# A change to a kernel

A Trainium2 kernel in raw Bass. Each change is traced through the code before it is run; then its result is given, and at the end why.

## The inputs

From the reference program:

~~~python
D_MODEL = 1024
BATCH = 1
SEQ = 512
DEPTH = 1
N_HEADS = 8
HEAD_DIM = 64
N_KV_GROUPS = 2
HEADS_PER_GROUP = N_HEADS // N_KV_GROUPS
ATTN_WIDTH = N_HEADS * HEAD_DIM
KV_WIDTH = N_KV_GROUPS * HEAD_DIM
CMP_BLOCK = 32
CMP_STRIDE = 16
CMP_HIDDEN = 128
SEL_BLOCK = 64
SEL_TOP = 16
WINDOW = 512
Q_CHUNK = 64
FORCE_BONUS = 1.0e4
NEG_INF = -1.0e30
CONV_CH = 512
CONV_WIDTH = 31
FFN_DIM = 2816
FFN_CONV_WIDTH = 3
NORM_EPS = 1e-6
IN_SIZES = (ATTN_WIDTH, KV_WIDTH, KV_WIDTH, KV_WIDTH, KV_WIDTH, KV_WIDTH, KV_WIDTH,
            3 * N_HEADS, 2 * CONV_CH, 2 * D_MODEL)
N_IN = sum(IN_SIZES)
DEPTH_2 = 2
GRID_W = 64
Q_BLOCK = 128
EPS = 1e-6
ROPE_THETA = 10000.0
A_HEADS = 8
A_KV_HEADS = 2
A_GROUPS = A_HEADS // A_KV_HEADS
A_Q = A_HEADS * HEAD_DIM
A_KV = A_KV_HEADS * HEAD_DIM
A_OUT = A_Q
B_HEADS = 8
B_NOPE = 64
B_ROPE = 32
B_V = 64
B_Q_LORA = 256
B_KV_LORA = 128
B_OUT = B_HEADS * B_V
C_HEADS = 16
C_KV_HEADS = 4
C_GROUPS = C_HEADS // C_KV_HEADS
WINDOW_2 = 128
def setup_inputs(seed=0):
    out = dict(first_inputs(seed))
    for name, value in second_inputs(seed + 1).items():
        if name != "x":
            out[name + "_2"] = value
    return out
def setup_inputs(seed=0):
    import zlib
    import numpy as np
    out = dict(_drawn_inputs(seed))
    spreads = {}
    factors = {'cmp_pe_k': 8.0,
     'cmp_pe_v': 2.926,
     'conv_dw_b': 3.756,
     'conv_ln_g': 2.813,
     'conv_ln_b': 7.92,
     'ffn_dw_b': 4.115,
     'norm_w_2': 8.0,
     'ada_b_2': 4.52,
     'a_q_norm_2': 8.0,
     'a_k_norm_2': 8.0,
     'b_q_lora_norm_2': 8.0,
     'b_kv_lora_norm_2': 8.0,
     'b_w_uq_2': 3.18,
     'b_w_uk_2': 3.374,
     'c_sink_2': 8.0,
     'final_norm_2': 2.842}
    for name, (base, spread) in spreads.items():
        noise = np.random.default_rng([zlib.crc32(name.encode()), seed]).standard_normal(out[name].shape)
        drawn = base * np.exp(spread * noise) if base else spread * noise
        out[name] = __import__('jax').numpy.asarray(drawn.astype(out[name].dtype))
    for name, factor in factors.items():
        out[name] = (out[name] * factor).astype(out[name].dtype)
    return out
~~~

## The kernel

This version passes the check below. Parts that the changes do not touch are left out, as marked.

~~~python
from contextlib import ExitStack
import numpy as np
import concourse.bass as bass
from concourse import mybir
F32 = mybir.dt.float32
F32R = mybir.dt.float32r
I32 = mybir.dt.int32
ACT = mybir.ActivationFunctionType
ALU = mybir.AluOpType
AX_X = mybir.AxisListType.X
P = 128
T = 512
TT = T // P
D = 1024
DC = D // P
EPS = 1e-6
NEG = -1.0e30
HEADS = 8
HD = 64
# ... lines 20 to 65 left out
PREP_V = (12, 13, 14, 15)
# ... lines 67 to 75 left out
    return a, a + 4
def c_slope(h):
# ... lines 78 to 83 stand in the diff
    return (i - 20) // 2 if 20 <= i < 36 and i % 2 == 0 else None
def ada_late(i):
    j = ADA_UP + i - DC
    return range(j, j + 1) if j < 6 * DC else ()
class Signal:
    def __init__(self, sem, name, known, found):
        self.sem, self.name, self.known, self.found, self.n = sem, name, known, found, 0
    def up(self, key, by=1):
        self.n += by
        self.found[(self.name, key)] = self.n
        return self.sem, by
    def at(self, key):
        return self.sem, self.known.get((self.name, key), 1)
class Banks:
    def __init__(self, tiles, signals, known, found):
        self.tiles, self.signals, self.known, self.found = tiles, signals, known, found
        self.last, self.turn = {}, {}
    def take(self, pe, pool, key):
        n = self.turn.get(pool, 0)
        self.turn[pool] = n + 1
        b = pool[n % len(pool)]
        if b in self.last:
            name, step = self.known.get(("freed", self.last[b]), ("sq_ready", "x"))
            pe.wait_ge(*self.signals[name].at(step))
        self.last[b] = key
        self.found[("bank", key)] = b
        return self.tiles[b]
    def of(self, key):
        return self.tiles[self.known.get(("bank", key), 0)]
    def freed(self, key, signal, step):
        self.found[("freed", key)] = (signal.name, step)
# ... lines 115 to 121 left out
def program(nc, d, out, known):
    found = {}
    ctx = ExitStack()
    with ctx:
# ... lines 126 to 128 left out
        def signal(name):
            signals[name] = Signal(ctx.enter_context(nc.semaphore(name)), name, known, found)
            return signals[name]
        bank = Banks([ctx.enter_context(nc.psum_tensor(f"bank{b}", [P, 512], F32)) for b in range(8)],
                     signals, known, found)
# ... lines 134 to 150 left out
        ident, ones = sb("ident", [P]), sb("ones", [2])
        cols = sb("cols", [NCOLS])
        stat = sb("stat", [24, 16])
        nmax, rsum, rinv = sb("nmax", [192]), sb("rsum", [192]), sb("rinv", [192])
        XB, AB = DC * T, 18048
# ... lines 156 to 166 left out
        def area(n, at=None):
            if at is not None:
# ... lines 169 to 184 left out
        w2k, w2v = area(HD), area(HD)
# ... lines 186 to 212 left out
        ada = area(2 * D).rearrange("p (s n) -> p s n", s=2)
        cact = area(D)
        spread2 = area(T)
        sqt = sb("sqt", [2, T])
# ... lines 217 to 223 stand in the diff
        area(NR, 0)
        ev = area(TT * P).rearrange("p (t n) -> p t n", t=TT)
# ... lines 226 to 235 left out
        sq_sum["o"] = abp[:, 0, 0, :]
# ... lines 237 to 252 left out
        sq_sum["z"] = p3.rearrange("p s h n -> p (s h n)")[:, 0:T]
# ... lines 254 to 266 left out
        pe_did = signal("pe_did")
# ... lines 268 to 270 left out
        sq_ready = signal("sq_ready")
        act_did = signal("act_did")
# ... lines 273 to 275 left out
        dve_did = signal("dve_did")
# ... lines 277 to 288 left out
        def ab_scale(p, half, qt, n=1):
# ... lines 290 to 305 left out
        def _(pe):
            mm = nc.tensor.matmul
# ... lines 308 to 311 left out
            def unit(name, i, src=h_parts, first=None, inline=True, pool=WIDE):
# ... lines 313 to 315 left out
                def piece(k):
# ... lines 317 to 322 left out
                    hi, lo = src(k)
                    for part, (w, x) in enumerate(((whi, hi), (whi, lo), (wlo, hi))):
                        m = mm(b[:, :], w[:, s, k * P:(k + 1) * P], x,
# ... lines 326 to 332 left out
            def turn_unit(name, i, src):
                pe.wait_ge(*act_did.at((name, i, "copy")))
                b = bank.take(pe, TR, (name, i, "T"))
                for tt in range(TT):
                    m = nc.tensor.transpose(b[:, tt * P:(tt + 1) * P], src[:, tt * P:(tt + 1) * P], ident[:, :])
                m.then_inc(*pe_did.up((name, i, "T")))
            def sums(name, c, n, src=None, ready=None, pool=TR):
                pe.wait_ge(*(ready(c) if ready else sq_ready.at((name, c))))
                if c == 0:
                    bank.take(pe, pool, (name, "sum"))
                b = bank.tiles[found[("bank", (name, "sum"))]]
                x = src[:, c, :] if src is not None else sqt[:, known.get(("sqslot", (name, c)), 0), :]
                for tt in range(TT):
                    m = mm(b[:, tt:tt + 1], x[:, tt * P:(tt + 1) * P], ones[:, 0:1],
                           start=(c == 0 and tt == 0), stop=(c == n - 1), skip_group_check=True)
                m.then_inc(*pe_did.up((name, "sum", c)))
# ... lines 349 to 361 stand in the diff
                for tt in range(TT):
                    m = mm(b[:, tt * P:(tt + 1) * P], stat[:, c0, at + tt:at + tt + 1].to_broadcast([P, P]),
                           ident[:, :], start=True, stop=True)
                m.then_inc(*pe_did.up((name, "spread")))
            def norm(name, c0=0):
                stats(name, DC)
                spread(name, c0)
            def n_scores(s):
# ... lines 370 to 376 left out
                for part, (q, k) in enumerate(((i, 8 + b), (4 + i, 8 + b), (i, 10 + b))):
                    for half in range(2):
                        rows = slice(64 * half, 64 * half + 64)
                        m = mm(banks[half][:, 0:L], qkr[rows, q, qt * P:(qt + 1) * P], qkr[rows, k, 0:L],
# ... lines 381 to 391 left out
            def n_values(s):
# ... lines 393 to 396 left out
                b = bank.tiles[found[("bank", ("O", "N", s // TT))]]
                for kt in range(qt + 1):
                    for half in range(2):
                        m = mm(b[64 * half:64 * half + 64, qt * P:(qt + 1) * P],
                               vtok[:, kt, br * P + half * HD:br * P + half * HD + HD],
                               npt[:, s % 2, half, kt * P:(kt + 1) * P], start=(kt == 0), stop=(kt == qt),
                               skip_group_check=True)
                m.then_inc(*pv_done.up(("N", s)))
            def n_spread(p):
                pe.wait_ge(*dve_did.at(("N", "rinv", p)))
                b = bank.take(pe, C_R, ("N", "R", p))
                for qt in range(TT):
                    for half in range(2):
                        x = n_col(p, half, qt)
                        m = mm(b[64 * half:64 * half + 64, qt * P:(qt + 1) * P],
# ... lines 412 to 505 left out
            for i in range(DC):
                u = UNIT[("y", i)]
                pe.wait_ge(w_split.sem, u + 1)
                for half, pool in ((0, SC), (1, OB)):
# ... lines 510 to 513 left out
                    for k in range(4):
                        kk = 4 * half + k
                        for part, (w, x) in enumerate(((whi, yhi(kk)), (whi, ylo(kk)), (wlo, yhi(kk)))):
                            m = mm(b[:, :], w[:, u % WS, kk * P:(kk + 1) * P], x,
# ... lines 518 to 521 left out
            for i in range(2 * FC):
                part = unit("up", i, src=y_parts, first=(lambda k: dve_did.at(("n2lo", k))) if i == 0 else None,
                            inline=False, pool=UP)
                for k in range(DC):
                    part(k)
                    if (i, k) == (0, 3):
                        sums_once("n2")
                    if (i, k) == (2, 3):
                        spread("n2", 0)
            def down_block(i, n):
# ... lines 532 to 534 left out
                for part, (w, x) in enumerate(((whi, hi), (whi, lo), (wlo, hi))):
                    m = mm(b[:, :], w[:, u % WS, n * P:(n + 1) * P], x,
# ... lines 537 to 547 left out
                    m = down_block(i, n)
                if i < LATE:
                    m.then_inc(*unit_done.up(u))
# ... lines 551 to 560 stand in the diff
                    m = down_block(i, n)
                    if n == DC - 1:
                        m.then_inc(*unit_done.up(UNIT[("down", i)]))
                    elif i == FC - 1:
# ... lines 565 to 568 left out
            def head_sums(c):
                pe.wait_ge(*sq_ready.at(("qk", c)))
                if c == 0:
                    bank.take(pe, TR, ("qk", "sum"))
                b = bank.tiles[found[("bank", ("qk", "sum"))]]
                for tt in range(TT):
                    m = mm(b[:, tt * 10 + 2 * c:tt * 10 + 2 * c + 2],
                           sqt[:, known.get(("sqslot", ("qk", c)), 0), tt * P:(tt + 1) * P], sel2[:, :],
                           start=(c == 0 and tt == 0), stop=(c == 4), skip_group_check=True)
                m.then_inc(*pe_did.up(("qk", "sum", c)))
# ... lines 579 to 593 left out
            pe.wait_ge(*dve_did.at(("qk", "stat")))
            b = bank.take(pe, TR, ("qk", "spread"))
            for tt in range(TT):
                for g in range(2):
                    at = EY + tt * 10 + 8 + g
                    m = mm(b[g * HD:(g + 1) * HD, tt * P:(tt + 1) * P], statf[:, at:at + 1].to_broadcast([P, HD]),
                           ident[:, :], start=True, stop=True)
            m.then_inc(*pe_did.up(("qk", "spread")))
# ... lines 602 to 628 left out
            def ab_values(s):
# ... lines 630 to 633 left out
                b = bank.tiles[found[("bank", ("O", "AB", p))]]
                for kt in range(TT):
                    for half in range(2):
                        v = ev[:, kt, half * HD:half * HD + HD] if p < 4 \
                            else vB[:, kt, (2 * p - 8 + half) * HD:(2 * p - 7 + half) * HD]
                        m = mm(b[64 * half:64 * half + 64, qt * P:(qt + 1) * P], v,
                               abt[:, s % 2, half, kt * P:(kt + 1) * P], start=(kt == 0), stop=(kt == TT - 1),
                               skip_group_check=True)
# ... lines 642 to 651 left out
            def values_b(tt):
# ... lines 653 to 655 left out
                mm(b[:, :], eckv[:, tt * P:(tt + 1) * P], uv, start=True, stop=True)\
                    .then_inc(*pe_did.up(("vB", tt)))
# ... lines 658 to 732 left out
            def c_values(i):
# ... lines 734 to 741 left out
                for kt in (qt - 1,) if qt < TT - 1 else (qt - 1, qt):
                    q0 = max(kt - 1, 0)
                    nq = min(kt + 1, TT - 1) - q0 + 1
                    for half in range(2):
                        g = p // 4 * 2 + half
                        m = mm(b[64 * half:64 * half + 64, q0 * P:(q0 + nq) * P], ov[:, kt, g * HD:(g + 1) * HD],
                               pt_c(p, half, kt, q0 - kt + 1, nq), start=(kt == 0), stop=(kt == TT - 1),
                               skip_group_check=True)
# ... lines 750 to 781 left out
        def _(pool):
            g = nc.gpsimd
            g.memset(ident[:, :], 0.0).then_inc(*pool_did.up("ident0"))
            g.memset(ones[:, :], 1.0).then_inc(*pool_did.up("ones"))
# ... lines 786 to 792 left out
            def split(turn, s):
                pool.wait_ge(landed[s].sem, turn * 16 + 16)
                g.tensor_tensor(whi[:, s, 0:2], raw[:, s, 0:2], ones[:, :], ALU.mult)
                g.tensor_scalar(whi[:, s, 2:D], raw[:, s, 2:D], 1.0, 1.0, ALU.mult, ALU.mult)\
# ... lines 797 to 808 left out
        def _(sp):
# ... lines 810 to 812 left out
            def load(turn, s, wait):
# ... lines 814 to 816 left out
                src = d["w"][bass.ds(u, 1)] if wait else d["w"][u:u + 1]
                sp.dma_start(raw[:, s, :], src.rearrange("a p n -> (a p) n")).then_inc(landed[s].sem, 16)
# ... lines 819 to 830 left out
        def _(act):
            A = nc.scalar.activation
            sqn = [0]
            def square(name, c, src, ready, scale=1.0):
                s = sqn[0] % 2
# ... lines 836 to 842 stand in the diff
                sqn[0] += 1
                if ready is not None:
# ... lines 845 to 850 stand in the diff
                    if shift is None:
                        A(hhi[:, c, :], hs[:, c % 2, :], ACT.Copy).then_inc(*act_did.up((name, "hhi", c)))
# ... lines 853 to 855 left out
            for c in range(DC):
                square("n1", c, xT[:, c, :], xload[c].at(0))
            act.wait_ge(*xload[DC - 1].at(0))
            act.dma_start(w1k, d["w1"][0].rearrange("p (j m) -> p j m", m=P)).then_inc(*w1load.up(("w1", 0), 16))
            act.dma_start(w2k, d["w2"][0]).then_inc(*tables_load.up("w2k", 16))
# ... lines 861 to 866 stand in the diff
            for c in range(CC):
                act.wait_ge(*unit_done.at(UNIT[("conv", 2 * c + 1)]))
                if c >= 2:
                    act.wait_ge(*dve_did.at(("z", c - 2)))
                A(hs[:, c % 2, :], bank.of(("conv", 2 * c + 1))[:, :], ACT.Tanh, scale=0.5)\
                    .then_inc(*act_did.up(("convgate", c)))
                bank.freed(("conv", 2 * c + 1), act_did, ("convgate", c))
            def q_evac(i):
                act.wait_ge(*unit_done.at(UNIT[("q", i)]))
                A(qkr[:, i, :], bank.of(("q", i))[:, :], ACT.Copy, scale=col("qsn", i))\
# ... lines 877 to 883 left out
            for i in range(4):
                if i == 2:
                    act.wait_ge(*dve_did.at("cubic"))
                    A(gel[:, 0, 256:256 + 4 * NCP], gel[:, 0, 128:128 + 4 * NCP], ACT.Tanh,
                      scale=0.7978845608028654).then_inc(*act_did.up("gelu"))
# ... lines 889 to 901 left out
                else:
                    A(gate3, turned[:, :, 0:24], ACT.Tanh, scale=0.5).then_inc(*act_did.up(("tok", j)))
# ... lines 904 to 906 left out
            def n_exp(s):
                i, b, qt = n_steps[s]
                L = (qt + 1) * P
                for half in range(2):
                    x = n_col(s // TT, half, qt)
                    act.wait_ge(*sm_ready.at(("N", s, half)))
                    A(np_[:, s % 3, half, 0:L], np_[:, s % 3, half, 0:L], ACT.Exp, bias=nmax[:, x:x + 1], scale=-1.0,
# ... lines 914 to 968 left out
            def gb_evac(i):
                act.wait_ge(*unit_done.at(UNIT[("gb", i)]))
                A(gbt[:, i, :], bank.of(("gb", i))[:, :], ACT.Tanh, scale=0.5).then_inc(*act_did.up(("gb", i)))
                bank.freed(("gb", i), act_did, ("gb", i))
            for i in range(DC):
# ... lines 974 to 977 left out
                if i == 5:
                    for c in range(CC):
# ... lines 980 to 985 left out
                        A(hs[:, c % 2, :], cacc[:, c, :], ACT.Tanh, scale=0.5).then_inc(*act_did.up(("zt", c)))
                if i == 6:
                    for c in range(CC):
                        act.wait_ge(*dve_did.at(("zs", c)))
                        A(yhi(4 + c), cacc[:, c, :], ACT.Copy, scale=0.5).then_inc(*act_did.up(("zhi", c)))
            for i in range(DC):
                act.wait_ge(*dve_did.at(("mg", i)))
                A(hhi[:, i, :], merged[:, i, :], ACT.Copy, scale=0.5).then_inc(*act_did.up(("mhi", i)))
# ... lines 994 to 997 left out
            for i in range(DC):
                square("n2", i, xT[:, i, :], dve_did.at(("x1", i)))
                A(yhi(i), xT[:, i, :], ACT.Copy, scale=col("n2g", i)).then_inc(*act_did.up(("n2hi", i)))
            act.wait_ge(*c_load.at("c"))
            A(ada[:, 0, :], cact, ACT.Tanh, scale=0.5).then_inc(*act_did.up("cact"))
            act.wait_ge(*pe_did.at(("n2", "spread")))
            A(spread2, bank.of(("n2", "spread"))[:, :], ACT.Copy).then_inc(*act_did.up("spread2"))
            bank.freed(("n2", "spread"), act_did, "spread2")
            def ffn_conv(i):
# ... lines 1007 to 1009 left out
                A(ua[:, i % 4, :], bank.of(("up", i))[:, :], ACT.Identity,
                  scale=col("ffw", order_up(i) * 3 + 2), bias=col("ffb", order_up(i)))\
                    .then_inc(*act_did.up(("uc", i)))
            def ffn_tanh(j):
                act.wait_ge(*dve_did.at(("ut", 2 * j)))
                A(bank.of(("up", 2 * j))[:, :], ua[:, (2 * j) % 4, :], ACT.Tanh, scale=0.5)\
                    .then_inc(*act_did.up(("ft", j)))
            def fa_high(i):
# ... lines 1018 to 1020 left out
                A(hhi[:, i % DC, :], fa[:, i, :], ACT.Copy, scale=0.5).then_inc(*act_did.up(("fhi", i)))
            def ada_load(j):
                if j >= 2:
                    act.wait_ge(*dve_did.at(("ada", j - 2)))
                elif j == 0:
# ... lines 1026 to 1029 left out
            for i in range(2 * FC):
# ... lines 1031 to 1035 left out
                if fa_first(i) is not None:
# ... lines 1037 to 1044 left out
            for i in range(DC):
                square("f", i, xT[:, i, :], dve_did.at(("x2", i)))
                square("e", i, xT[:, i, :], None, scale=col("fg", i))
            act.wait_ge(*unit_done.at(UNIT[("down", FC - 1)]))
# ... lines 1049 to 1054 stand in the diff
                A(dst, bank.of((name, i))[:, :], func, scale=scale).then_inc(*act_did.up(key or (name, i)))
            def square_unit(name, i, key, c):
                act.wait_ge(*unit_done.at(UNIT[(name, i)]))
                square(key, c, bank.of((name, i))[:, :], None)
# ... lines 1059 to 1063 left out
            def squared(name, i, key, c, dst, scale):
                act.wait_ge(*unit_done.at(UNIT[(name, i)]))
                square(key, c, bank.of((name, i))[:, :], None)
                evac(name, i, dst, ACT.Copy, scale)
# ... lines 1068 to 1073 left out
            for i in range(4):
                squared("eq", i, "qk", i, eq[:, i, :], col("qn"))
            squared("ek", 0, "qk", 4, ek[:, :], col("kn"))
            evac("ev", 0, evtmp, key=("ev", 0, "copy"))
            bank.freed(("ev", 0), act_did, ("ev", 0, "copy"))
            def gate_tanh(name, i):
                act.wait_ge(*unit_done.at(UNIT[(name, i)]))
                A(esg[:, i + (4 if name == "egb" else 0), :], bank.of((name, i))[:, :], ACT.Tanh, scale=0.5)\
# ... lines 1082 to 1095 left out
            def ab_exp(s):
                p, qt = ab_steps[s]
                for half in range(2):
                    x = n_col(p, half, qt)
                    act.wait_ge(*sm_ready.at(("AB", s)))
                    A(abp[:, s % 3, half, :], abp[:, s % 3, half, :], ACT.Exp, bias=nmax[:, x:x + 1],
                      scale=ab_scale(p, half, qt), accum_out=rsum[:, x:x + 1]).then_inc(*p_ready.up(("AB", s, half)))
# ... lines 1103 to 1115 left out
            for i in range(n + 7):
                if i in PREP_V:
                    tt = i - PREP_V[0]
                    prep_copy("vB", tt, vB[:, tt, :], P)
# ... lines 1120 to 1131 left out
                if i >= 8 and (i - 8) % TT == 0:
                    p = (i - 8) // TT
                    act.wait_ge(*dve_did.at(("AB", "y", p)))
                    A(yhi(p) if p < 4 else qkr[:, p - 4, :], sqt[:, p % 2, :], ACT.Copy, scale=0.5)\
# ... lines 1136 to 1141 stand in the diff
                evac("oq", i, yhi(i), scale=col("qsc", i))
            for i in range(2):
                evac("ok", i, okr[:, i, :])
            for i in range(2):
                evac("ov", i, otmp[:, i, :], key=("ov", i, "copy"))
# ... lines 1147 to 1149 left out
            def og_evac(i):
# ... lines 1151 to 1153 left out
                A(osg[:, i % 3, :], bank.of(("og", i))[:, :], ACT.Tanh, scale=0.5).then_inc(*act_did.up(("og", i)))
            def c_exp(i):
                p, qt = c_steps[i]
                w = c_window(qt)[1] * P
                for half in range(2):
                    x = c_col(p, half, qt)
                    act.wait_ge(*sm_ready.at(("C", i, half)))
                    A(p3[:, i % 3, half, 0:w], p3[:, i % 3, half, 0:w], ACT.Exp, bias=nmax[:, x:x + 1],
                      scale=-1.0, accum_out=rsum[:, x:x + 1]).then_inc(*p_ready.up(("C", i, half)))
# ... lines 1163 to 1173 left out
            for i in range(n + 5):
# ... lines 1175 to 1185 left out
                if i >= 8 and (i - 8) % TT == 0:
                    p = (i - 8) // TT
                    act.wait_ge(*dve_did.at(("C", "y", p)))
# ... lines 1189 to 1212 stand in the diff
                dve.wait_ge(*sq_ready.at((name, c)))
                if c:
                    dve.wait_ge(*dve_did.at((name, "acc", c - 1)))
                    V.tensor_tensor(sq_sum[name], sq_sum[name], x, ALU.add).then_inc(*dve_did.up((name, "acc", c)))
                else:
                    V.tensor_copy(sq_sum[name], x).then_inc(*dve_did.up((name, "acc", c)))
            def h_split(name, src, gain, shift=None):
                dve.wait_ge(*pe_did.at((name, "spread")))
                b = bank.of((name, "spread"))
                for c in range(DC + 1):
                    if c < DC:
                        if c >= 2:
                            dve.wait_ge(*dve_did.at((name, "h", c - 2)))
                        V.scalar_tensor_tensor(hs[:, c % 2, :], src(c), gain(c), b[:, :], ALU.mult, ALU.mult)\
# ... lines 1227 to 1229 left out
                    if c >= 1:
                        k = c - 1
                        dve.wait_ge(*act_did.at((name, "hhi", k)))
                        if shift is None:
# ... lines 1234 to 1239 left out
            def norm(name, gain, src=lambda c: xT[:, c, :], scale=1.0 / D, shift=None):
                dve.wait_ge(*pe_did.at((name, "sum", DC - 1) if name == "n1" else (name, "sum")))
                rstd(name, 0, scale)
                h_split(name, src, gain, shift)
# ... lines 1244 to 1247 left out
            norm("n1", lambda c: col("n1g", c))
# ... lines 1249 to 1420 left out
            def neg_mean():
                dve.wait_ge(*pe_did.at(("mu", "sum", CC - 1)))
                V.tensor_scalar(stat[:, 2, 0:TT], bank.of(("mu", "sum"))[:, 0:TT], -1.0 / CONV_CH, None, ALU.mult)\
                    .then_inc(*dve_did.up(("mu", "stat")))
# ... lines 1425 to 1431 left out
            def var_rstd():
                dve.wait_ge(*pe_did.at(("var", "sum", CC - 1)))
# ... lines 1434 to 1496 left out
            for i in range(DC):
                dve.wait_ge(*unit_done.at(UNIT[("wout", i)]))
                dve.wait_ge(*xload[i].at(1))
# ... lines 1500 to 1506 stand in the diff
            dve.wait_ge(*pe_did.at(("n2", "sum")))
            rstd("n2", 0, 1.0 / D)
# ... lines 1509 to 1512 left out
            def ada_unit(j):
# ... lines 1514 to 1519 left out
                for half, acc in enumerate((modc, modp)):
                    at = slice(half * 512, half * 512 + 512)
                    V.tensor_tensor_reduce(ada[:, j % 2, at], bank.tiles[CACT[half]][:, :], ada[:, j % 2, at], 1.0, 0.0,
                                           ALU.mult, ALU.add, acc[:, j // (3 * DC), j % (3 * DC):j % (3 * DC) + 1])\
# ... lines 1524 to 1553 left out
            for i in range(2 * FC):
# ... lines 1555 to 1560 left out
                if fa_first(i) is not None:
# ... lines 1562 to 1578 left out
            for i in range(DC):
# ... lines 1580 to 1583 left out
                V.tensor_tensor(xT[:, i, :], xT[:, i, :], bank.of(("down", i))[:, :], ALU.add)\
                    .then_inc(*dve_did.up(("x2", i)))
                bank.freed(("down", i), dve_did, ("x2", i))
# ... lines 1587 to 1594 stand in the diff
                dve.wait_ge(*pe_did.at((name, "spread")))
                for c in range(DC):
                    V.scalar_tensor_tensor(xT[:, c, :], xT[:, c, :], gain(c), bank.of((name, "spread"))[:, :],
# ... lines 1598 to 1610 stand in the diff
            dve.wait_ge(*pe_did.at(("f", "spread")))
            for c in range(DC):
                V.scalar_tensor_tensor(xT[:, c, :], xT[:, c, :], col("fg", c), bank.of(("f", "spread"))[:, :],
                                       ALU.mult, ALU.mult).then_inc(*dve_did.up(("xn", c)))
            bank.freed(("f", "spread"), dve_did, ("xn", DC - 1))
            def rope(x, t, cos, sin, last):
# ... lines 1617 to 1619 left out
                V.tensor_tensor(x, x, t, ALU.add).then_inc(*dve_did.up(last))
                dve.wait_ge(*dve_did.at(last))
            dve.wait_ge(*pe_did.at(("cq", "sum", 1)))
            rstd("cq", 8, 1.0 / 256)
            link(V.tensor_scalar(stat[:, 9, 0:TT], stat[:, 8, 0:TT], 96.0 ** -0.5, None, ALU.mult))
            dve.wait_ge(*pe_did.at(("ckv", "sum", 0)))
            rstd("ckv", 11, 1.0 / P)
            dve.wait_ge(*tabload.at("all"))
            for c in range(4):
# ... lines 1629 to 1639 stand in the diff
            bank.freed(("ckv", "spread"), dve_did, "ckv")
            dve.wait_ge(*act_did.at(("ek", 0)))
            dve.wait_ge(*pe_did.at(("qk", "spread")))
            link(V.tensor_tensor(ek[:, :], ek[:, :], bank.of(("qk", "spread"))[:, :], ALU.mult))
            bank.freed(("qk", "spread"), dve_did, ("link", dve_did.n - 1))
# ... lines 1645 to 1685 left out
            def ab_out(p):
# ... lines 1687 to 1697 left out
                V.tensor_tensor(sqt[:, p % 2, :], bank.of(("O", "AB", p))[:, :], sgr, ALU.mult)\
# ... lines 1699 to 1701 left out
            for i in range(n + 7):
                if i < n:
                    ab_max(i)
                if i >= 4 and i % TT == 0 and i <= n:
# ... lines 1706 to 1708 left out
                    V.reciprocal(rinv[:, x:x + 8], rsum[:, x:x + 8]).then_inc(*dve_did.up(("AB", "rinv", p)))
# ... lines 1710 to 1718 left out
                if i >= 9 and (i - 9) % TT == 0:
# ... lines 1720 to 1722 left out
                    V.scalar_tensor_tensor(lo, sqt[:, p % 2, :], 0.5, hi.bitcast(F32), ALU.mult, ALU.subtract)\
                        .then_inc(*dve_did.up(("ey", p)))
            def residual(name, i, layer, key):
                dve.wait_ge(*unit_done.at(UNIT[(name, i)]))
                V.scalar_tensor_tensor(xT[:, i, :], bank.of((name, i))[:, :], modc[:, layer, 2 * DC + i:2 * DC + i + 1],
                                       xT[:, i, :], ALU.mult, ALU.add).then_inc(*dve_did.up((key, i)))
                bank.freed((name, i), dve_did, (key, i))
            for i in range(DC):
# ... lines 1731 to 1737 stand in the diff
                dve.wait_ge(*act_did.at((name, i)))
                V.scalar_tensor_tensor(lo, bank.of((name, i))[:, :], scale, hi.bitcast(F32), ALU.mult, ALU.subtract)\
# ... lines 1740 to 1768 left out
            def c_sums(p):
# ... lines 1770 to 1772 left out
                V.reciprocal(rinv[:, x:x + 8], rsum[:, x:x + 8]).then_inc(*dve_did.up(("C", "rinv", p)))
# ... lines 1774 to 1812 left out
                    V.scalar_tensor_tensor(ylo(p), otmp[:, p % 2, :], 0.5, yhi(p).bitcast(F32),
                                           ALU.mult, ALU.subtract).then_inc(*dve_did.up(("oy", p)))
            for i in range(DC):
# ... lines 1816 to 1822 stand in the diff
    import concourse.bacc as bacc
    from concourse.bass_utils import run_bass_kernel_spmd
    a = {k: np.asarray(v) for k, v in inputs.items()}
# ... lines 1826 to 1829 left out
    at = np.cumsum([0, 512, 128, 128, 128, 128, 128, 128, 24, 1024, 2048])
    col = lambda w, start, n=P: w[:, start:start + n]
    pair = lambda w, start, h0, h1: cat(col(w, start + h0 * HD, HD), col(w, start + h1 * HD, HD))
    up, down = a["ffn_w_up"][0], a["ffn_w_down"][0]
    even, odd = a["even_w_in_2"][0], a["odd_w_in_2"][0]
    eo = np.cumsum([0, 512, 128, 128, 512, 256, 128, 32, 512])
    e_rows = np.concatenate([h * HD + np.arange(HD) for i in range(4) for h in (i, i + 4)] + [np.arange(512, 1024)])
    n_rows = np.concatenate([np.arange(h * HD, (h + 1) * HD) for i in range(4) for h in (i, i + 4)])
    c_rows = np.concatenate([np.arange(h * HD, (h + 1) * HD) for p in range(DC) for h in c_heads(p)])
    parts = {
        "conv": lambda i: col(w_in, at[8] + (i % 2) * CONV_CH + i // 2 * P),
        "tok": lambda i: col(w_in, at[4]) if i == 0 else col(w_in, at[6]) if i == 1
        else cat(col(w_in, at[7], 24), zeros((D, P - 24), np.float32)),
# ... lines 1843 to 1845 left out
        "gb": lambda i: col(w_in, at[9] + D + i * P),
# ... lines 1847 to 1851 left out
        "ekr": lambda i: cat(zeros((D, 64), np.float32), col(even, eo[6], 32), zeros((D, 32), np.float32)),
# ... lines 1853 to 1864 left out
    w = np.empty((NU, P, D), np.float32)
    for n, (name, i) in enumerate(UNITS):
        if name == "down":
            w[n] = down[i * P:(i + 1) * P]
        else:
            w[n] = parts[name](i).reshape(DC, P, P).transpose(1, 0, 2).reshape(P, D)
# ... lines 1871 to 1911 left out
    half = np.arange(P)[:, None] % 32
# ... lines 1913 to 1932 left out
    _, known = build({})
# ... lines 1934 to 1937 left out
~~~

## The check

Each version is built for the chip and then run in the instruction-level simulator with its race detector on. The run must end, and the outputs must be finite and agree with the reference within bounds. A version can fail by a data race, a semaphore race, a deadlock, NaN or inf, wrong values, a read of memory that it has not written, or a refusal by the build. The simulator fills memory that was never written with NaN and refuses most reads of bytes that still belong to an earlier tile.

## Change 1, to the kernel above

~~~diff
--- before.py
+++ after.py
@@ -78,6 +78,7 @@
     return 2.0 ** (-8.0 * (h + 1) / C_HEADS)
 def order_up(i):
     return i // 2 + (i % 2) * FC
+ROOTS = ("n1", "fe", "o", "z")
 ADA_AT = 4
 ADA_UP = 2 * FC - ADA_AT
 def fa_first(i):
@@ -217,7 +218,7 @@
         modc, modp = sb("modc", [2, 3 * DC]), sb("modp", [2, 3 * DC])
         sq_sum = {"n2": arena[:, tail + T:tail + 2 * T], "f": ua[:, 0, :], "e": ua[:, 1, :]}
         statf = stat[:].rearrange("p a b -> p (a b)")
-        EY, EV, ET = 256, 296, 336
+        EY, EV = 256, 296
         def st40(at):
             return statf[:, at:at + 40]
         ecq = chunks(arena[:, 10 * T:12 * T], 2)
@@ -349,13 +350,19 @@
             def stats(name, n, src=None, ready=None, pool=TR):
                 for c in range(n):
                     sums(name, c, n, src, ready, pool)
+            def sums_of(name, b, at=0):
+                last = sqt[:, known.get(("sqslot", (name, DC - 1)), 0), :]
+                pe.wait_ge(*dve_did.at((name, "acc", DC - 2)))
+                for src in (sq_sum[name], last):
+                    if src is last:
+                        pe.wait_ge(*sq_ready.at((name, DC - 1)))
+                    for tt in range(TT):
+                        m = mm(b[:, at + tt:at + tt + 1], src[:, tt * P:(tt + 1) * P], ones[:, 0:1],
+                               start=(src is not last and at + tt == 0), stop=(src is last), skip_group_check=True)
+                return m
             def sums_once(name, pool=TR):
-                pe.wait_ge(*dve_did.at((name, "acc", DC - 1)))
                 b = bank.take(pe, pool, (name, "sum"))
-                for tt in range(TT):
-                    m = mm(b[:, tt:tt + 1], sq_sum[name][:, tt * P:(tt + 1) * P], ones[:, 0:1],
-                           start=True, stop=True, skip_group_check=True)
-                m.then_inc(*pe_did.up((name, "sum")))
+                sums_of(name, b).then_inc(*pe_did.up((name, "sum")))
             def spread(name, c0, pool=TR, at=0):
                 pe.wait_ge(*dve_did.at((name, "stat")))
                 b = bank.take(pe, pool, (name, "spread"))
@@ -551,10 +558,7 @@
             def double_sums():
                 b = bank.take(pe, (0,), ("fe", "sum"))
                 for half, name in enumerate(("f", "e")):
-                    pe.wait_ge(*dve_did.at((name, "acc", DC - 1)))
-                    for tt in range(TT):
-                        m = mm(b[:, half * TT + tt:half * TT + tt + 1], sq_sum[name][:, tt * P:(tt + 1) * P],
-                               ones[:, 0:1], start=True, stop=True, skip_group_check=True)
+                    m = sums_of(name, b, half * TT)
                 m.then_inc(*pe_did.up(("fe", "sum")))
             for n in range(DC):
                 for i in range(LATE, FC):
@@ -836,7 +840,9 @@
                 if sqn[0] >= 2:
                     act.wait_ge(*sqkeys[sqn[0] - 2])
                 found[("sqslot", (name, c))] = s
-                if name in sq_sum:
+                if name in sq_sum and c == DC - 1:
+                    sqkeys.append(pe_did.at(("fe" if name in "fe" else name, "sum")))
+                elif name in sq_sum:
                     sqkeys.append(dve_did.at((name, "acc", c)))
                 else:
                     sqkeys.append(pe_did.at((name, "sum", c)))
@@ -845,6 +851,10 @@
                     act.wait_ge(*ready)
                 A(sqt[:, s, :], src, ACT.Square, scale=scale).then_inc(*sq_ready.up((name, c)))
             sqkeys = []
+            def root(name, n=TT):
+                b = bank.of((name, "sum"))
+                act.wait_ge(*dve_did.at((name, "square")))
+                A(stat[:, 0, 0:n], b[:, 192:192 + n], ACT.Sqrt).then_inc(*act_did.up((name, "root")))
             def h_high(name, n=DC, shift=None):
                 for c in range(n):
                     act.wait_ge(*dve_did.at((name, "hs", c)))
@@ -861,6 +871,7 @@
             act.dma_start(w2v, d["w2"][1]).then_inc(*tables_load.up("w2v", 16))
             act.dma_start(dist, d["dist"]).then_inc(*tables_load.up("d", 16))
             act.dma_start(distc, d["distc"]).then_inc(*tables_load.up("dist", 16))
+            root("n1")
             h_high("n1")
             act.wait_ge(*dve_did.at(("n1", "hs", DC - 1)))
             act.dma_start(w1v, d["w1"][1].rearrange("p (j m) -> p j m", m=P)).then_inc(*w1v_load.up(("w1", 1), 16))
@@ -1049,6 +1060,7 @@
             for dst, name in ((cosA, "cosA"), (sinA, "sinA"), (cosT, "cosT"), (sinT, "sinT"), (uk, "uk"), (uv, "uv")):
                 act.dma_start(dst, d[name]).then_inc(*tabload.up(name, 16))
             act.dma_start(late[:, 2 * T:2 * T + 1536], d["uq"]).then_inc(*tabload.up("all", 16))
+            root("fe", 2 * TT)
             h_high("e", shift=lambda c: modc[:, 0, c:c + 1])
             def evac(name, i, dst, func=ACT.Copy, scale=1.0, key=None):
                 act.wait_ge(*unit_done.at(UNIT[(name, i)]))
@@ -1136,6 +1148,7 @@
                         .then_inc(*act_did.up(("AB", "yhi", p)))
             for i in range(DC):
                 square("o", i, xT[:, i, :], dve_did.at(("x3", i)))
+            root("o")
             h_high("o", shift=lambda c: modc[:, 1, c:c + 1])
             act.dma_start(distC, d["distC"]).then_inc(*tabload.up("distC", 16))
             for i in range(DC):
@@ -1189,24 +1202,33 @@
                     A(yhi(p), otmp[:, p % 2, :], ACT.Copy, scale=0.5).then_inc(*act_did.up(("C", "yhi", p)))
             for i in range(DC):
                 square("z", i, xT[:, i, :], dve_did.at(("x4", i)))
+            root("z")
         @block.vector
         def _(dve):
             V = nc.vector
             def link(ins):
                 ins.then_inc(*dve_did.up(("link", dve_did.n)))
                 dve.wait_ge(dve_did.sem, dve_did.n)
-            def inverse_root(y, v, t):
+            def newton(y, v, t):
+                link(V.scalar_tensor_tensor(t, v, -0.5, y, ALU.mult, ALU.mult))
+                link(V.tensor_tensor(t, t, y, ALU.mult))
+                link(V.scalar_tensor_tensor(y, t, 1.5, y, ALU.add, ALU.mult))
+            def inverse_root(y, b, n, key=None):
+                v, t = b[:, 128:128 + n], b[:, 192:192 + n]
+                if key in ROOTS:
+                    V.reciprocal(t, v).then_inc(*dve_did.up((key, "square")))
+                    dve.wait_ge(*act_did.at((key, "root")))
+                    newton(y, v, t)
+                    return
                 link(V.tensor_scalar(t.bitcast(I32), v.bitcast(I32), 1, None, ALU.logical_shift_right))
                 link(V.tensor_scalar(y.bitcast(I32), t.bitcast(I32), -1.0, float(0x5f3759df), ALU.mult, ALU.add))
                 for step in range(3):
-                    link(V.scalar_tensor_tensor(t, y, -0.5, y, ALU.mult, ALU.mult))
-                    link(V.tensor_tensor(t, t, v, ALU.mult))
-                    link(V.scalar_tensor_tensor(y, t, 1.5, y, ALU.add, ALU.mult))
+                    newton(y, v, t)
             def rstd(name, c0, scale):
-                v, y, t = stat[:, c0 + 1, 0:TT], stat[:, c0, 0:TT], stat[:, c0 + 2, 0:TT]
-                link(V.tensor_scalar(v, bank.of((name, "sum"))[:, 0:TT], scale, EPS, ALU.mult, ALU.add))
+                b = bank.of((name, "sum"))
+                link(V.tensor_scalar(b[:, 128:128 + TT], b[:, 0:TT], scale, EPS, ALU.mult, ALU.add))
+                inverse_root(stat[:, c0, 0:TT], b, TT, name)
                 bank.freed((name, "sum"), dve_did, ("link", dve_did.n - 1))
-                inverse_root(y, v, t)
                 found[("dve_did", (name, "stat"))] = dve_did.n
             def add_square(name, c):
                 x = sqt[:, known.get(("sqslot", (name, c)), 0), :]
@@ -1500,7 +1522,8 @@
                 V.tensor_tensor(xT[:, i, :], xT[:, i, :], bank.of(("wout", i))[:, :], ALU.add)\
                     .then_inc(*dve_did.up(("x1", i)))
                 bank.freed(("wout", i), dve_did, ("x1", i))
-                add_square("n2", i)
+                if i < DC - 1:
+                    add_square("n2", i)
                 dve.wait_ge(*act_did.at(("n2hi", i)))
                 V.scalar_tensor_tensor(ylo(i), xT[:, i, :], col("n2g", i), yhi(i).bitcast(F32),
                                        ALU.mult, ALU.subtract).then_inc(*dve_did.up(("n2lo", i)))
@@ -1587,8 +1610,6 @@
                 if i:
                     add_square("f", i - 1)
                     add_square("e", i - 1)
-            add_square("f", DC - 1)
-            add_square("e", DC - 1)
             def norm_in_place(name, gain, key):
                 dve.wait_ge(*pe_did.at((name, "sum")))
                 rstd(name, 0, 1.0 / D)
@@ -1598,13 +1619,14 @@
                                            ALU.mult, ALU.mult).then_inc(*dve_did.up((key, c)))
                 bank.freed((name, "spread"), dve_did, (key, DC - 1))
             dve.wait_ge(*pe_did.at(("fe", "sum")))
-            y, v, t = (stat[:, c, 0:2 * TT] for c in (0, 1, 2))
-            link(V.tensor_scalar(v[:, 0:TT], bank.of(("fe", "sum"))[:, 0:TT], 1.0 / D, EPS, ALU.mult, ALU.add))
-            link(V.tensor_scalar(v[:, TT:2 * TT], v[:, 0:TT], EPS * D, None, ALU.mult))
-            link(V.tensor_tensor(v[:, TT:2 * TT], v[:, TT:2 * TT], bank.of(("fe", "sum"))[:, TT:2 * TT], ALU.add))
+            b = bank.of(("fe", "sum"))
+            v, w = b[:, 128:128 + 2 * TT], stat[:, 2, 0:TT]
+            link(V.tensor_scalar(v[:, 0:TT], b[:, 0:TT], 1.0 / D, EPS, ALU.mult, ALU.add))
+            link(V.tensor_scalar(w, v[:, 0:TT], EPS * D, None, ALU.mult))
+            link(V.tensor_tensor(w, b[:, TT:2 * TT], w, ALU.add))
+            link(V.tensor_scalar(v[:, TT:2 * TT], w, 1.0 / D, None, ALU.mult))
+            inverse_root(stat[:, 0, 0:2 * TT], b, 2 * TT, "fe")
             bank.freed(("fe", "sum"), dve_did, ("link", dve_did.n - 1))
-            link(V.tensor_scalar(v[:, TT:2 * TT], v[:, TT:2 * TT], 1.0 / D, None, ALU.mult))
-            inverse_root(y, v, t)
             for name in ("e", "f"):
                 found[("dve_did", (name, "stat"))] = dve_did.n
             h_split("e", lambda c: xT[:, c, :], lambda c: fgn[:, c:c + 1], shift=lambda c: modc[:, 0, c:c + 1])
@@ -1629,11 +1651,11 @@
                 dve.wait_ge(*act_did.at(("eq", c)))
                 rope(eq[:, c, :], rtmp, cosA, sinA, ("eq", c))
             dve.wait_ge(*pe_did.at(("qk", "sum", 4)))
-            v, y, t = st40(EV), st40(EY), st40(ET)
-            link(V.tensor_scalar(v, bank.of(("qk", "sum"))[:, 0:40], 1.0 / HD, EPS, ALU.mult, ALU.add))
+            b = bank.of(("qk", "sum"))
+            link(V.tensor_scalar(b[:, 128:168], b[:, 0:40], 1.0 / HD, EPS, ALU.mult, ALU.add))
+            inverse_root(st40(EY), b, 40)
             bank.freed(("qk", "sum"), dve_did, ("link", dve_did.n - 1))
-            inverse_root(y, v, t)
-            V.tensor_scalar(v, y, HD ** -0.5, None, ALU.mult).then_inc(*dve_did.up(("qk", "stat")))
+            V.tensor_scalar(st40(EV), st40(EY), HD ** -0.5, None, ALU.mult).then_inc(*dve_did.up(("qk", "stat")))
             dve.wait_ge(*pe_did.at(("ckv", "spread")))
             V.tensor_tensor(eckv[:, :], eckv[:, :], bank.of(("ckv", "spread"))[:, :], ALU.mult)\
                 .then_inc(*dve_did.up("ckv"))
@@ -1731,7 +1753,6 @@
                 residual("eout", i, 0, "x3")
                 if i:
                     add_square("o", i - 1)
-            add_square("o", DC - 1)
             norm("o", lambda c: gn[:, 1, c:c + 1], shift=lambda c: modc[:, 1, c:c + 1])
             link(V.tensor_scalar(nsink[:, :], col("sink", 0, C_HEADS), -1.0, None, ALU.mult))
             def low(name, i, hi, lo, scale):
@@ -1816,7 +1837,6 @@
                 residual("oout", i, 1, "x4")
                 if i:
                     add_square("z", i - 1)
-            add_square("z", DC - 1)
             norm_in_place("z", lambda c: col("fn", c), "res")
     return found
 def kernel(**inputs):
~~~

### Trace

1. Hunks in order.
 - `ROOTS` is new: n1, fe, o, z.
 - `ET` goes away, with its 40 columns of `stat`.
 - `sums_of` replaces the matmuls of `sums_once` and `double_sums`. It adds two sources per column: `sq_sum[name]` after acc 6, and the `sqt` slot of chunk 7 after `sq_ready`.
 - `square` keys chunk 7's slot on the PE sum.
 - `root` is a ScalarE Sqrt from bank columns 192+ into `stat[:, 0, 0:n]`. It is called for n1, fe, o and z.
 - `newton`, `inverse_root` and `rstd` move v and t into the sum's PSUM bank, at columns 128 and 192. The frees move after the root.
 - The chunk-7 `add_square` calls go for n2, f, e, o and z.
 - The fe and qk statistics follow the same layout.

2. Accumulate flags in `sums_of`, for n2 with at=0. The first trip (src=`sq_sum`, tt=0) has start True and clears the bank's bits. For tt=1..3 start is False with clear bits, so each overwrites its column. The second source has start False with bits set on columns 0..3, so it adds. The result is acc(0..6) plus square 7. The Trainium skill's PSUM page says a matmul without the first flag adds where the bit is set and overwrites where it is clear.

3. The same for fe. f uses at=0: one start on column 0, then columns 1..3, then the adds. e uses at=4: `at + tt == 0` is never true, so there is no second clear. Columns 4..7 have clear bits from f's start, overwrite, and then add. Could e's start wipe f's sums? None is issued. `src is last` compares objects from the same tuple, so the flags are as intended.

4. Does PE read sources that are complete? `sq_sum[name]` after `dve_did.at((name, "acc", DC - 2))`: with the removals, acc 6 is the last accumulation. For n2 the guard `if i < DC - 1` yields 0..6. For f and e, `add_square(.., i - 1)` at i=1..7 yields 0..6, and likewise for o and z. The sqt read waits `sq_ready.at((name, DC - 1))`, raised by the square itself.

5. Is the chunk-7 slot kept until PE has read it? The square two later waits on `sqkeys[sqn[0] - 2]`. For n2, f0 waits on n2's acc 6 and e0 waits on `pe_did.at(("n2", "sum"))`. f7 and e7 are consecutive squares, so they use different slots. Both carry `("fe", "sum")`, since "f" and "e" are substrings of "fe" while "n2", "o" and "z" are not. The next two squares wait on that sum. After o7, z1 waits on o's sum. DVE also writes sqt in `ab_out`, but that follows `pe_did.at(("qk", "sum", 4))` on DVE.

6. Is any wait left on an acc 7 key that no longer exists, which would default to 1? The printed waits on it were in `sums_once` and `double_sums`, both replaced, and `square` now branches before using it. `add_square` waits on c-1 only. Closed for the printed lines.

7. Cycle check on fe. DVE's i=7 trip raises x2 7, then does f6 and e6. ACT f7 waits x2 7 and f6's acc; e7 waits e6's acc. PE waits acc 6 and both squares, then raises fe's sum. DVE wakes, raises `("fe", "square")`, and waits on the root. ACT reaches `root("fe", 2 * TT)` after the squares, `unit_done` for down and some DMA starts. PE has issued every down block for DVE's x2 values by then, so nothing needs a later step. No cycle.

8. n1: ACT meets `root("n1")` after squares and DMA issue. DVE waits on `("n1", "sum", 7)`, writes the reciprocal, and ACT goes on. `h_high("n1")` needs hs, which needs the spread, which needs stat; all come after the root. o and z have the root directly after their squares. n2 at (i,k)=(0,3): PE waits acc 6 and square 7, and of PE, DVE's n2 loop needs only wout units already issued. DVE's n2 path has no root call, and n2 is outside ROOTS.

9. Operand legality, with v and t in PSUM and y in SBUF. `scalar_tensor_tensor(t, v, -0.5, y)`, `tensor_tensor(t, t, y)` and `scalar_tensor_tensor(y, t, 1.5, y)` each have one PSUM tensor input. In fe, `tensor_tensor(w, b[:, TT:2*TT], w)` has w in `stat[:, 2]`, which is SBUF, so again one. The skill's limit is one PSUM tensor input for VectorE. All writes are 4 bytes wide, the int32 bitcasts included. ScalarE may read PSUM. The columns fit: 128+40=168 < 192, and 192+40=232 < 512.

10. Never-written reads? v is written by `tensor_scalar` before `reciprocal`; t is written by `reciprocal` (or the shift) before any read; fe writes both halves of v before `inverse_root`. y is written before `newton`: for a `ROOTS` name by ACT, with `newton` after the `act_did` wait, and otherwise by the second `tensor_scalar`. `root` writes `stat[:, 0]`; every ROOTS `rstd` has c0=0 and fe's y is `stat[:, 0, 0:8]`, so they match.

11. Bank conflicts: PE ends its sum before DVE starts. DVE's reciprocal signals at completion before ACT reads, and DVE sits in the root wait while ACT reads. `bank.freed(..., ("link", dve_did.n - 1))` now follows `inverse_root`: `link` evaluates its key before the increment, so n-1 names the final Newton step, after every PSUM access. For fe and qk the same line also stands after the root.

12. WAR on `stat[:, 0]` by ACT: for fe, the n2 spread was awaited by ACT itself (`spread2`). For o, DVE waited on the e and f spreads before raising o's "square". For z, DVE waited on o's spread in `h_split`. Ordered.

13. Values: sqrt(1/v) followed by y(1.5 - 0.5·v·y²) polishes the estimate. The non-root path does three such steps as before, with the multiply order swapped. fe's e variance is still (sum_e + v_f·EPS·D)/D. qk writes EV from EY, and the spread reads `EY + ...` still. Scratch v at c0+1 is no longer in `stat`; `stat[:, 9]` is written from `stat[:, 8]` explicitly.

14. `var_rstd`'s body is left out, so whether it calls `inverse_root` or only `rstd` is not visible. `rstd`'s own signature is unchanged.

15. Weighing: no fault appears in the printed lines. The riskiest new access is ScalarE reading the sum bank between two VectorE uses. `act.wait_ge(*dve_did.at((name, "square")))` and `dve.wait_ge(*act_did.at((key, "root")))` close it on both sides. The forecast is that the version should pass, with the left-out callers as the main residual risk.

Verdict before the run: it passes the check (chance of passing: 86 in 100).

### Result

The version passed the check. It also gave the right result on a Trainium2 chip.

## Why change 1 passed

A near version produced NaN or inf:

~~~text
NonfiniteError: dt.float32@arena_set+12416:[[18048, 128], [1, 512]]_acted has 65466 nonfinite elements, 99.8931884765625%
~~~

From that version to this one (the hunks that bear on the fault; 12 others are left out):

~~~diff
--- before.py
+++ after.py
@@ -79,4 +79,5 @@
 def order_up(i):
     return i // 2 + (i % 2) * FC
+ROOTS = ("n1", "fe", "o", "z")
 ADA_AT = 4
 ADA_UP = 2 * FC - ADA_AT
@@ -846,4 +852,8 @@
                 A(sqt[:, s, :], src, ACT.Square, scale=scale).then_inc(*sq_ready.up((name, c)))
             sqkeys = []
+            def root(name, n=TT):
+                b = bank.of((name, "sum"))
+                act.wait_ge(*dve_did.at((name, "square")))
+                A(stat[:, 0, 0:n], b[:, 192:192 + n], ACT.Sqrt).then_inc(*act_did.up((name, "root")))
             def h_high(name, n=DC, shift=None):
                 for c in range(n):
@@ -1196,14 +1210,23 @@
                 ins.then_inc(*dve_did.up(("link", dve_did.n)))
                 dve.wait_ge(dve_did.sem, dve_did.n)
-            def inverse_root(y, b, n):
-                v, t = b[:, 128:128 + n], b[:, 192:192 + n]
-                link(V.tensor_scalar(y, v, 0.5, None, ALU.mult))
+            def newton(y, v, t):
                 link(V.scalar_tensor_tensor(t, v, -0.5, y, ALU.mult, ALU.mult))
                 link(V.tensor_tensor(t, t, y, ALU.mult))
                 link(V.scalar_tensor_tensor(y, t, 1.5, y, ALU.add, ALU.mult))
+            def inverse_root(y, b, n, key=None):
+                v, t = b[:, 128:128 + n], b[:, 192:192 + n]
+                if key in ROOTS:
+                    V.reciprocal(t, v).then_inc(*dve_did.up((key, "square")))
+                    dve.wait_ge(*act_did.at((key, "root")))
+                    newton(y, v, t)
+                    return
+                link(V.tensor_scalar(t.bitcast(I32), v.bitcast(I32), 1, None, ALU.logical_shift_right))
+                link(V.tensor_scalar(y.bitcast(I32), t.bitcast(I32), -1.0, float(0x5f3759df), ALU.mult, ALU.add))
+                for step in range(3):
+                    newton(y, v, t)
             def rstd(name, c0, scale):
                 b = bank.of((name, "sum"))
                 link(V.tensor_scalar(b[:, 128:128 + TT], b[:, 0:TT], scale, EPS, ALU.mult, ALU.add))
-                inverse_root(stat[:, c0, 0:TT], b, TT)
+                inverse_root(stat[:, c0, 0:TT], b, TT, name)
                 bank.freed((name, "sum"), dve_did, ("link", dve_did.n - 1))
                 found[("dve_did", (name, "stat"))] = dve_did.n
~~~

The place most easily broken is the seed of the Newton step. `newton` computes y(1.5 − 0.5·v·y²), which settles on 1/√v from any positive y with v·y² below 3; above 3 a step flips the sign of y. In this version a `ROOTS` name seeds y through `V.reciprocal(t, v)` and `ACT.Sqrt`, so v·y² is near 1 and one step polishes it. Other callers seed with `float(0x5f3759df)` and run `for step in range(3)`. That convergence rule is arithmetic on the code.

The near version set `V.tensor_scalar(y, v, 0.5, None, ALU.mult)` and took one step for every caller. There v·y² is v³/4, so for any v above about 2.29 the single step gives a negative result. At v = 1 the result is 0.6875 instead of 1. At v = 10, y = 5 becomes 5·(1.5 − 125) = −617.5 instead of 0.316. Every norm whose v is not near 1.59, where v³/4 is 1, then scales by a wrong factor.

The message reports an activation output with 65466 of 128 × 512 = 65536 elements nonfinite. Likely a later activation was driven out of range by those factors. The message names neither that instruction nor the first bad norm. Of the differing lines printed here, only the seed and the single step change the computed values; the 12 hunks left out cannot be weighed from this page.

The trace in hindsight. The forecast was right. Step 13 decided it on values: "sqrt(1/v) followed by y(1.5 - 0.5·v·y²) polishes the estimate", which is the property that the near version lacked. That step did not test how far a seed may be off; the bound is v·y² below 3. Steps 2 to 5 recount correctly: one start per bank, acc 0 to 6, and f7 and e7 in different slots. Step 7 leaned on the left-out place where `double_sums` is called, and step 14 left `var_rstd` open; the pass settles both for this build. Step 15 ranked the ScalarE bank read as riskiest; its two waits do close it, but the near run failed on the seed instead.

To carry over. When a change rewrites an inverse root, work the seed and the number of Newton steps by hand with a small and a large v: the seed must keep v·y² below 3, and a single step needs a seed already near 1/√v.
